# A change to a kernel

A Trainium2 kernel in raw Bass. Each change is traced through the code before it is run; then its result is given, and at the end why.

## The inputs

From the reference program:

~~~python
D_MODEL = 2048
BATCH = 1
SEQ = 256
DEPTH = 2
DEC_BATCH = 8
DEC_SEQ = 8
PAST_LEN = 2048
PAGE_SIZE = 128
W_GLA = 3 * D_MODEL // 8
W_LRU = 3 * D_MODEL // 8
W_RET = D_MODEL - W_GLA - W_LRU
H_GLA = 4
DV_GLA = W_GLA // H_GLA
DK_GLA = DV_GLA // 2
GLA_RANK = 16
GLA_TAU = 16.0
H_LRU = 8
BLK_LRU = W_LRU // H_LRU
LRU_CONV = 4
LRU_C = 8.0
H_RET = 4
DK_RET = W_RET // H_RET
DV_RET = W_RET // H_RET
ROPE_BASE = 10000.0
D_FF = 5632
FFN_CONV = 3
CHUNK = 64
EPS = 1e-6
IN_SIZES = (H_GLA * DK_GLA, H_GLA * DK_GLA, W_GLA, GLA_RANK, W_GLA, W_LRU, W_LRU, W_RET, W_RET, W_RET, W_RET)
N_IN = sum(IN_SIZES)
kernel_name = "hymba_gla_rglru_retention_convffn_step"
~~~

The reference program's inputs, by name, type and shape:

~~~text
x_prompt: float32 [1, 256, 2048]
x_sample: float32 [8, 8, 2048]
state_gla: float32 [2, 8, 4, 96, 192]
state_ret: float32 [2, 8, 4, 128, 128]
state_lru: float32 [2, 8, 768]
state_lru_conv: float32 [2, 8, 3, 768]
state_ffn_conv: float32 [2, 8, 2, 11264]
c_prompt: float32 [1, 2048]
c_sample: float32 [8, 2048]
norm1_g: float32 [2, 2048]
norm2_g: float32 [2, 2048]
final_g: float32 [2048]
w_ada: float32 [2, 2048, 12288]
b_ada: float32 [2, 12288]
w_in: float32 [2, 2048, 5904]
gla_w_alpha: float32 [2, 16, 384]
gla_b_alpha: float32 [2, 384]
gla_norm_g: float32 [2, 768]
lru_conv_w: float32 [2, 4, 768]
lru_conv_b: float32 [2, 768]
lru_w_a: float32 [2, 8, 96, 96]
lru_b_a: float32 [2, 768]
lru_w_x: float32 [2, 8, 96, 96]
lru_b_x: float32 [2, 768]
lru_lambda: float32 [2, 768]
ret_norm_g: float32 [2, 512]
w_out: float32 [2, 2048, 2048]
ffn_w_up: float32 [2, 2048, 11264]
ffn_conv_w: float32 [2, 3, 11264]
ffn_conv_b: float32 [2, 11264]
ffn_w_down: float32 [2, 5632, 2048]
~~~

## The kernel

This version passes the check below. Parts that the changes do not touch are left out, as marked.

~~~python
import concourse.bass as bass
from concourse import mybir
from concourse.alu_op_type import AluOpType as ALU
from contextlib import ExitStack
from dataclasses import dataclass
import math
D = 2048
DEPTH = 2
SEQ = 256
NS, TS = 8, 8
T = SEQ + NS * TS
W3 = 768
WR = 512
H = 4
DK, DV = 96, 192
DR = 128
RANK = 16
D_FF = 5632
P = 128
KC = D // P
NB_FF = 2 * D_FF // P
GB = NB_FF // 8
EPS = 1e-6
QSCALE = DK ** -0.5
SP = slice(0, SEQ)
SS = slice(SEQ, T)
PARTS = (8, 8, 6)
FULL = ((0, 128), (128, 128))
LOOK = 4
LAG = 2
AHEAD = 2
ADA_COLS = 1024
SUPERS = 6 * D // ADA_COLS
FIRST = (0, 2)
KT, KVS, RKT_AT = range(39, 72, 10), range(41, 72, 10), range(109, 119, 3)
BEHIND_KT, AMID_KVS, BEHIND_RKT = 0.25, 0.5, 0.25
LATE = (6, 7, 8, 9)
C_N1, C_N2, C_BADA = 0, 16, 32
C_GN, C_CW, C_CB, C_BA, C_BX, C_LAM, C_RN, C_FG, C_AL = 128, 134, 158, 164, 170, 176, 182, 186, 202
C_FF = 256
SH1, SC1, GA1, SH2, SC2 = (16 * i for i in range(5))
LEVELS = (64, 32, 16, 8, 4, 2, 1, 0)
def ga2(l):
    return 80 + 16 * l
def mod_at(l, s):
    return ga2(l) + 8 * (s - 10) if s >= 10 else 8 * s
def gla_segments(h):
    if h % 2 == 0:
        return [(h // 2 * 3, 0, 128, 0), (h // 2 * 3 + 1, 0, 64, 128)]
    return [(h // 2 * 3 + 1, 64, 64, 0), (h // 2 * 3 + 2, 0, 128, 64)]
# ... lines 51 to 66 left out
    def w_in(kind, i, col, width=256, widths=FULL):
        return Panel(kind, l, i, "w_in", l * D, KC, 0, "H", col, width, widths)
    def blocks(block, col, n):
        return [w_in("z", block + 2 * i, col + 256 * i) for i in range(n)]
    def out(part, q, k0, nk):
        return Panel(part, l, q, "w_out", l * D + 128 * k0, nk, k0, "M", 256 * q)
    def low_half(p):
        return Panel(p.kind + "a", l, p.i, p.mat, p.row, KC // 2, 0, p.act, p.col, p.width, p.widths)
    def high_half(p):
        return Panel(p.kind, l, p.i, p.mat, p.row + D // 2, KC // 2, KC // 2, p.act, p.col, p.width, p.widths)
# ... lines 77 to 94 left out
def hole(w):
    if w in KT:
        return BEHIND_KT
    if w in KVS:
        return AMID_KVS
    return BEHIND_RKT if w in RKT_AT else 0
def visits(l):
    heads = [33 + 10 * h + k for h in range(H) for k in (0, 2, 4, 6, 8)]
    if l == 0:
        return [15, 17, 19, 21, 23, 25, 27, 28] + heads + [73, 74, 76, 77, 79, 80, 82, 83, 85, 86, 88, 89, 91, 92, 94, 95, 97, 98, 100, 101,
                         103, 104, 106, 107, 109, 111, 112, 113, 115, 116, 117, 118, 119, 121, 122, 123]
    return heads + [73, 75, 77, 84, 92, 96, 98, 100, 109, 112, 115, 121]
def stream():
# ... lines 108 to 110 left out
    for l in range(DEPTH):
        for half, some in enumerate(layer_panels(l)):
# ... lines 113 to 137 left out
            for at, p in enumerate(some):
                if p in (some[0], panels.get(("qk", 0, 0))):
                    order += [(x, u) for u in range(p.nk // 4) for x in some[at:at + 2]]
                elif (p, 0) not in order:
                    order += [(p, u) for u in range(p.nk // 4)]
            later = []
            for _, of, x in beside.pop(-1, []):
                count += 1
                marks.append((len(grans), "A", of, x, count, len(units)))
                units.append(("A", of, x, count))
            for w, (p, u) in enumerate(order):
                while later and later[0][0] <= w - AHEAD:
                    _, a, mark = later.pop(0)
                    marks[mark] += (len(units),)
                    units.append(a)
# ... lines 153 to 156 left out
                for kind, of, x in beside.pop(w, []):
                    if kind == "A":
                        count += 1
                        later.append((w, ("A", of, x, count), len(marks)))
                    marks.append((len(grans) + (hole(w) if kind == "A" and half == 0 else 0), kind, of, x, count))
            for _, a, mark in later:
                marks[mark] += (len(units),)
                units.append(a)
# ... lines 165 to 182 left out
def job_table():
    par = [f"par{i}" for i in range(7)]
    order = [(0, "c")] + [(0, f"x{t}_{k}") for t in range(3) for k in range(4)] + [(0, n) for n in par] + [(0, "ss1")]
    order += [(0, f"first{s}") for s in FIRST]
    for l in range(DEPTH):
        order += [(l, n) for n in mixer_jobs()] + [(l, f"hist{j}") for j in range(3)] + [(l, "ss2")]
        if l + 1 < DEPTH:
            order.append((l + 1, "par0"))
        order += [(l, f"xo{j}") for j in range(6)]
        order += [(l + 1, n) for n in (par[1:] if l + 1 < DEPTH else []) + ["ss1"]]
    order += [(0, f"y{t}_{k}") for k in range(4) for t in range(3)]
    return {name: i for i, name in enumerate(order)}
# ... lines 195 to 212 left out
def build(nc, I, O):
    f32, f32r, u8 = mybir.dt.float32, mybir.dt.float32r, mybir.dt.uint8
    ACT = mybir.ActivationFunctionType
    PANEL, GRAN, UNITS, MARKS = stream()
    JOB = job_table()
    POS = positions(PANEL)
    NG = len(GRAN)
    ctx = ExitStack()
    with ctx:
        base = (nc.sbuf_base + 31) // 32 * 32
        spot = [base]
        def at(name, shape, dt, offset):
            return nc.alloc_sbuf_tensor_at(name, shape, dt, offset=offset)
        def new(name, shape, dt):
            size = math.prod(shape[1:]) * (1 if dt == u8 else 4)
            t = at(name, shape, dt, spot[0])
            spot[0] += (size + 31) // 32 * 32
            return t
        X = new("X", [P, KC, T], f32)
        HH = new("HH", [P, KC, T], f32r)
        HL = new("HL", [P, KC, T], f32r)
        m_at = spot[0]
        MH = new("MH", [P, KC, T], f32r)
        ML = new("ML", [P, KC, T], f32r)
        RAW = new("RAW", [P, 4, 4, 256], f32)
        WHI = new("WHI", [P, 4, 2, 256], f32r)
        WLO = new("WLO", [P, 4, 2, 256], f32r)
        z_at = spot[0]
        Z = new("Z", [P, 48, T], f32)
        CST = new("CST", [P, 244], f32)
        PAR = new("PAR", [P, 608], f32)
        MOD = new("MOD", [P, 112, 9], f32)
        CACT = new("CACT", [P, KC, 32], f32)
        RS = new("RS", [P, T], f32)
        TMP2 = new("TMP2", [P, 2, 64], f32)
        KEEP = new("KEEP", [P, T], f32)
        ROWS = new("ROWS", [P, 256], f32)
        EB = new("EB", [DK, 2, 10], f32)
        C8 = new("C8", [P, 3, 6], f32)
        H0 = new("H0", [P, 6, 8], f32)
        EO = new("EO", [P, 2, DV], f32)
        assert spot[0] <= nc.sbuf_usable_end, (spot[0], nc.sbuf_usable_end)
        IDENT, ONES = CST[:, 0:128], CST[:, 128:129].broadcast_to([P, 128])
        HIND = CST[:, 132:156].rearrange("p (t h) -> p t h", h=4)
        RIND = CST[:, 156:172].rearrange("p (t h) -> p t h", h=4)
        SEL = CST[0:64, 172:176]
        PICK = CST[:, 176:212]
        OWN = CST[:, 212:244]
        BLK = T * 4
        n_at = m_at - 2 * KC * BLK
        l_at = m_at - KC * BLK
        XIN = at("XIN", [P, 3, D], f32, n_at)
        SROWS = at("SROWS", [P, len(FIRST), 256], f32, m_at)
        CIN = at("CIN", [9, D], f32, z_at + 34 * BLK)
        SQ = at("SQ", [P, KC, T], f32, l_at)
        STG = at("STG", [P, 7, 128], f32, z_at + 22 * BLK)
        NT = at("NT", [P, 6, T], f32, z_at + 26 * BLK)
        SL = at("SL", [P, W3], f32, z_at + 28 * BLK)[32:64]
        WAL = at("WAL", [RANK, H * DK], f32, z_at + 32 * BLK)
        VTM = at("VTM", [P, 3, W3], f32, m_at)
        MSK = at("MSK", [P, 8, 192], f32, m_at)
        BC = at("BC", [DK, H, T], f32, m_at + 9216)
        DE = at("DE", [DK, H, T], f32, m_at + 14336)
        QP = at("QP", [DK, 2, T], f32, m_at + 19456)
        KP = at("KP", [DK, 2, T], f32, m_at + 22016)
        LA2 = at("LA2", [DK, H, T], f32, m_at + 19456)
        ATT = at("ATT", [P, 2, T], f32, m_at + 24576)
        ST = at("ST", [DK, 10, DV], f32, m_at + 27136)
        KTM = at("KTM", [P, 3, DK], f32, m_at + 34816)
        KTMM = at("KTMM", [64, 4, DK], f32, m_at + 35968)
        GM = at("GM", [P, 8, 192], u8, m_at + 39040)
        assert 39040 + 1536 <= 2 * KC * BLK
        OSQ = at("OSQ", [P, 6, T], f32, m_at + 9216)
        GLR = at("GLR", [RANK, T], f32, m_at + 9216)
        HR = [at("HRG", [H, 2, T], f32, m_at + 17920), at("HRR", [H, 2, T], f32, z_at + 26 * BLK)]
        GW = [at("GWA", [P, 6, 192], f32, m_at + 28160), at("GWX", [P, 6, 192], f32, m_at + 32768)]
        OLC = at("OLC", [27, W3], f32, z_at + 28 * BLK)
        RVT = [at("RVT0", [P, WR], f32, m_at + 15360), at("RVT1", [P, WR], f32, m_at + 17408),
               at("RVT2", [64, WR], f32, m_at + 35840)]
        XE = at("XE", [P, 6, 347], f32, z_at + 40 * BLK)
        CY = at("CY", [P, 344], f32, z_at + 40 * BLK + 8352)
        LCO = at("LCO", [P, 6, 27], f32, z_at + 26 * BLK)
        AA = at("AA", [P, 6, T], f32, z_at)
        U0 = at("U0", [P, 6, 8], f32, z_at + 7 * BLK + 192)
        LHO = at("LHO", [P, 6, 9], f32, z_at + 7 * BLK + 1056)
        GI = at("GI", [P, 6, T], f32, z_at + 8 * BLK)
        GR = at("GR", [P, 6, T], f32, z_at + 14 * BLK)
        XC = at("XC", [P, 6, T], f32, z_at + 20 * BLK)
        OLH = at("OLH", [9, W3], f32, z_at + 5632)
        ROT = at("ROT", [P, 2, H, T], f32, m_at + 7680)
        RAT = at("RAT", [P, 2, T], f32, z_at + 18 * BLK)
        RKT = at("RKT", [P, 3, DR], f32, z_at + 20 * BLK)
        RKM = at("RKM", [64, 4, DR], f32, z_at + 22 * BLK)
        RQE = at("RQE", [P, 2, T], f32, z_at + 30 * BLK)
        RG = at("RG", [P, H, T], f32, z_at + 8 * BLK)
        COS = at("COS", [P, T], f32, z_at + 44 * BLK)
        SIN = at("SIN", [P, T], f32, z_at + 45 * BLK)
        RD = at("RD", [P, H, 192], f32, n_at + 2560)
        QD = at("QD", [P, H, T], f32, n_at + 5632)
        KD = at("KD", [P, 2, H], f32, n_at + 10752)
        RST = at("RST", [P, H, 10, DR], f32, l_at)
        STF = at("STF", [P, 1408], f32, z_at)
        HIST = at("HIST", [P, NB_FF, 16], f32, z_at + 36 * BLK)
        XO = at("XO", [P, GB, 18, 8], f32, z_at + 41 * BLK)
        EXT = at("EXT", [P, 4, 338], f32, z_at)
        YC = at("YC", [P, 4, 338], f32, z_at + 5 * BLK)
        HF = at("HF", [P, 2, T], f32, z_at + 10 * BLK)
        OUTF = at("OUTF", [P, 1408], f32, z_at + 12 * BLK)
        OUTP = at("OUTP", [16, 1408], f32, z_at + 17 * BLK)
        YO = at("YO", [P, 3, D], f32, m_at)
        PS = ctx.enter_context(nc.psum_tensor("PS", [P, 8, 512], f32))
        def sem(name):
            return ctx.enter_context(nc.semaphore(name))
# ... lines 326 to 358 left out
        decay_ready = sem("decay_ready")
        qk_ready = sem("qk_ready")
        ktm_ready = sem("ktm_ready")
        ktmm_ready = sem("ktmm_ready")
# ... lines 363 to 405 left out
        silu_done = sem("silu_done")
        hid_f32 = sem("hid_f32")
        hid_hi = sem("hid_hi")
        hid_ready = sem("hid_ready")
        xo_rows = sem("xo_rows")
        rows_out = sem("rows_out")
        yn_ready = sem("yn_ready")
        y_rows = sem("y_rows")
        y_out = sem("y_out")
        block = ctx.enter_context(nc.Block())
        def job_value(name, l):
            return JOB[l, name] + 1
        def bank(name, l):
            return PS[:, 4 + JOB[l, name] % 3, :]
        def freed(name, l):
            return bank_free[JOB[l, name] % 3]
        def pair_of(p):
            return PS[:, p.n % 2 * 2:p.n % 2 * 2 + 2]
        def evicted(p):
            return pair_free[p.n % 2], p.n // 2 + 1
        def ffn_pairs():
            first = 0
            for p, n in enumerate(PARTS):
                yield p, n, first
                first += n
        tiles = [(slice(0, 128), 128), (slice(128, 256), 128), (slice(256, 320), 64)]
        def rows2(ap):
            return ap.rearrange("l k n -> (l k) n")
        WEIGHTS = {n: rows2(I[n]) for n in ("w_in", "w_out", "ffn_w_up", "ffn_w_down")}
        w_ada = rows2(I["w_ada"])
        VT = [(t, k) for t in range(3) for k in range(2)]
        @block.sync
        def _(sp):
            for i, (kind, a, b, value) in enumerate(UNITS):
                if i >= 4:
                    was, _, _, freed_at = UNITS[i - 4]
                    if was == "A":
                        sp.wait_ge(ada_used, freed_at)
                    else:
                        sp.wait_ge(split_ready, freed_at)
                if kind == "A":
                    row, col = a * D + P * (b % KC), ADA_COLS * (b // KC)
                    sp.dma_start(RAW[:, i % 4].rearrange("p c n -> p (c n)"),
                                 w_ada[row:row + P, col:col + ADA_COLS]).then_inc(raw_loaded[i % 4], 16)
                else:
                    row = a.row + 512 * b
                    src = WEIGHTS[a.mat][row:row + 512, a.col:a.col + a.width].rearrange("(c p) n -> p c n", p=P)
                    sp.dma_start(RAW[:, i % 4, :, 0:a.width], src).then_inc(raw_loaded[i % 4], 16)
        @block.gpsimd
        def _(pool):
            def hold(s, v):
                pool.wait_ge(s, v)
                pool.sem_inc(credits, 1)
            def params(l):
                def rows(name, tile, r0, n, width=128):
                    src = I[name]
                    if len(src.shape) == 3:
                        src = src.rearrange("l a n -> l (a n)")
                    src = src[l:l + 1, :].rearrange("o (k p) -> (o k) p", p=width)
                    pool.dma_start(STG[r0:r0 + n, tile, 0:width], src).then_inc(params_in, 16)
# ... lines 466 to 482 left out
            def sum_squares(n):
                for i in range(1, 7):
                    pool.wait_ge(sq_ready, 8 * n + i + 1)
                    op = nc.gpsimd.tensor_tensor(SQ[:, 0:2], SQ[:, 0:2], SQ[:, 2 * i:2 * i + 2], ALU.add)
                    if i < 6:
                        nc.gpsimd.drain()
                op.then_inc(sum_ready, 1)
# ... lines 490 to 498 left out
            for l in range(DEPTH):
# ... lines 500 to 502 left out
                pool.dma_start(SL[24:32], I["state_lru"][l]).then_inc(sl_in, 16)
                def by_head(ap, h):
                    return ap[l, :, h, :, :].rearrange("b d v -> d b v")
                def gla_load(h):
                    pool.dma_start(ST[:, 0:NS, :], by_head(I["state_gla"], h)).then_inc(state_in, 16)
# ... lines 508 to 570 left out
        def _(act):
            A = nc.scalar.activation
            made, passed, marks = [0], [0], [0]
            def drain():
                nc.scalar.drain()
            def signal(s, n=1):
                nc.scalar.drain().then_inc(s, n)
            def his_below(end):
                for g in range(made[0], min(end, NG)):
                    p, c, u = GRAN[g]
                    if c % 4 == 0:
                        act.wait_ge(raw_loaded[u % 4], 16 * (u // 4 + 1))
                    if g >= 4:
                        act.wait_ge(split_used, g - 3)
                    A(WHI[:, g % 4], RAW[:, u % 4, c % 4:c % 4 + 2, :], ACT.Copy).then_inc(hi_ready, 1)
                made[0] = max(made[0], min(end, NG))
# ... lines 587 to 614 left out
            def ada_rows(to):
                while marks[0] < len(MARKS) and MARKS[marks[0]][0] <= to:
                    _, kind, _, x, count = MARKS[marks[0]][:5]
                    if kind == "A" and x % KC == KC - 1:
                        act.wait_ge(ada_used, count)
                        A(ROWS[:], PS[:, 7, 0:256], ACT.Copy).then_inc(rows_ready, 1)
                    marks[0] += 1
            def his_to(to):
                for g in range(passed[0], to):
                    ada_rows(g)
                    his_below(g + 1 + LOOK)
                    if GRAN[g][0].end == g + 1:
                        evict(GRAN[g][0])
                passed[0] = max(passed[0], to)
                ada_rows(to)
            def take(name, l, out, cols, rows=slice(0, P), func=ACT.Copy, **kw):
                act.wait_ge(job_done, job_value(name, l))
                src = bank(name, l)[rows, cols[0]:cols[1]]
                if len(out.shape) == 3:
                    src = src.rearrange("p (a b) -> p a b", a=out.shape[1])
                return A(out, src, func, **kw)
            def squares(i):
                A(SQ[:, 2 * i:2 * i + 2], X[:, 2 * i:2 * i + 2], ACT.Square).then_inc(sq_ready, 1)
            def root(value):
                act.wait_ge(ms_ready, value)
                A(RS[:], RS[:], ACT.Sqrt).then_inc(rms_ready, 1)
            def hn_his(l, n, sc, sh, pairs, on):
                for i in pairs:
                    act.wait_ge(hn_f32, 16 * l + 8 * n + i + 1)
                    s = i % 3 * 2
                    for j in range(2):
                        c = 2 * i + j
                        A(NT[:, s + j, SP], NT[:, s + j, SP], ACT.Identity, scale=MOD[:, sc + c, 0:1], bias=MOD[:, sh + c, 0:1])
                    drain()
                    A(HH[:, 2 * i:2 * i + 2], NT[:, s:s + 2], ACT.Copy).then_inc(hn_hi, 1)
                    on(i)
            def hn_all(l, n, sc, sh, first):
                his_below(first + LOOK)
                hn_his(l, n, sc, sh, range(8), lambda i: his_below(first + 2 * i if i >= 3 else 0))
            def gla_decay(l, h, k):
                n = T if LEVELS[k] <= 4 else SEQ
                act.wait_ge(diff_ready, l * 32 + 8 * h + k + (2 if k == 6 else 1))
                A(DE[:, k % 2, 0:n], DE[:, k % 2, 0:n], ACT.Abs)
                drain()
                A(DE[:, k % 2, 0:n], DE[:, k % 2, 0:n], ACT.Exp, scale=-1.0).then_inc(decay_ready, 1)
            def gla(l):
                e = POS[l, "alpha0"]
                his_to(e - LAG)
                act.wait_ge(alpha_in, l + 1)
                A(LA2[:], DE[:], ACT.Abs)
                A(C8[:, 0, :], PAR[:, C_LAM:C_LAM + 6], ACT.Abs)
                his_to(e - LAG + 1)
# ... lines 667 to 676 left out
                for h in range(H):
                    for k in range(1, 7):
                        gla_decay(l, h, k)
                        if k == 5:
                            act.wait_ge(diff_ready, l * 32 + 8 * h + 7)
                            A(DE[:, 2, :], DE[:, 2, :], ACT.Exp)
                            A(DE[:, 3, :], BC[:, h, :], ACT.Exp)
                            A(EB[:, h % 2, 0:2], BC[:, h, 127:256:128], ACT.Exp)
                            A(EB[:, h % 2, 2:10], BC[:, h, 263:320:8], ACT.Exp)
# ... lines 686 to 858 left out
        def _(dve):
            V = nc.vector
            HHf, MHf = HH[:].bitcast(f32), MH[:].bitcast(f32)
            made, passed, marks, turned = [0], [0], [0], [0]
            def drain():
                V.drain()
            def signal(s, n=1):
                V.drain().then_inc(s, n)
            def los_below(end):
                for g in range(made[0], min(end, NG)):
                    _, c, u = GRAN[g]
                    dve.wait_ge(hi_ready, g + 1)
                    V.tensor_tensor(WLO[:, g % 4], RAW[:, u % 4, c % 4:c % 4 + 2, :], WHI[:, g % 4].bitcast(f32),
                                    ALU.subtract).then_inc(split_ready, 1)
                made[0] = max(made[0], min(end, NG))
# ... lines 874 to 889 left out
            def add_half(p):
                low, src = PANEL[p.kind + "a", p.l, p.i], pair_of(p)
                dve.wait_ge(split_used, p.end)
                dve.wait_ge(*evicted(low))
                if p.kind == "qk":
                    z = Z[0:DK, 2 * p.i:2 * p.i + 2, :]
                    V.scalar_tensor_tensor(z, src[0:DK, :, 0:T], QSCALE if p.i < 2 else 1.0, z,
                                           ALU.mult, ALU.add).then_inc(pair_free[p.n % 2], 1)
                else:
                    z = Z[:, p.i:p.i + 2, :]
                    V.tensor_tensor(z, src[:, :, 0:T], z, ALU.add).then_inc(pair_free[p.n % 2], 1)
            def scale_by(sc, c):
                drain()
                V.scalar_tensor_tensor(MOD[:, sc:sc + 8, :], MOD[:, sc:sc + 8, :], 1.0,
                                       PAR[:, c:c + 8].unsqueeze(2).broadcast_to([P, 8, 9]), ALU.add, ALU.mult)
                drain()
            def modulation(l, s, src, done):
                first = mod_at(l, s)
                V.tensor_tensor(MOD[:, first:first + 8, :], src.rearrange("p (m s) -> p m s", s=9),
                                PAR[:, C_BADA + 8 * s:C_BADA + 8 * s + 8].unsqueeze(2).broadcast_to([P, 8, 9]),
                                ALU.add).then_inc(done, 1)
                if s in (2, 3):
                    scale_by(SC1 + 8 * (s - 2), C_N1 + 8 * (s - 2))
                if s in (8, 9):
                    scale_by(SC2 + 8 * (s - 8), C_N2 + 8 * (s - 8))
            def ada_rows(to):
                while marks[0] < len(MARKS) and MARKS[marks[0]][0] <= to:
                    _, kind, l, s = MARKS[marks[0]][:4]
                    if kind == "M":
                        turned[0] += 1
                        dve.wait_ge(mod_done, turned[0])
                        modulation(l, s, PS[:, 7, 256:328], mod_free)
                    marks[0] += 1
# ... lines 923 to 936 left out
            def job_wait(name, l):
                dve.wait_ge(job_done, job_value(name, l))
            def job(name, l):
                los_to(POS[l, name] - LAG)
                job_wait(name, l)
                return bank(name, l)
            def rms(name, l, value):
                job_wait(name, l)
                V.tensor_scalar(RS[:], bank(name, l)[:, 0:T], 1.0 / D, EPS, ALU.mult, ALU.add).then_inc(freed(name, l), 1)
                signal(ms_ready)
                dve.wait_ge(rms_ready, value)
                V.reciprocal(RS[:], RS[:])
                drain()
            def apply_norm(l, n, sc, sh, pairs, on):
                def low(i):
                    dve.wait_ge(hn_hi, l * 16 + 8 * n + i + 1)
                    V.tensor_tensor(HL[:, 2 * i:2 * i + 2], NT[:, i % 3 * 2:i % 3 * 2 + 2], HHf[:, 2 * i:2 * i + 2],
                                    ALU.subtract).then_inc(hn_ready, 2)
# ... lines 955 to 963 left out
                    if i > pairs[0]:
                        low(i - 1)
                    on(i)
                low(pairs[-1])
                drain()
            def norm_all(l, n, sc, sh, first):
                los_below(first + LOOK)
                apply_norm(l, n, sc, sh, range(8), lambda i: los_below(first + 2 * i - 2 if i >= 4 else 0))
            def take_par(i, l):
                c, n, np_ = ((0, 128, P), (128, 74, P), (256, 88, P), (344, 88, P), (432, 88, P), (520, 88, P), (C_AL, 4, DK))[i]
                job_wait(f"par{i}", l)
                V.tensor_copy(PAR[0:np_, c:c + n], bank(f"par{i}", l)[0:np_, 0:n]).then_inc(freed(f"par{i}", l), 1)
            def gla(l):
                for h in range(H):
                    b = job(f"alpha{h}", l)
                    V.tensor_scalar(DE[:, h, :], b[0:DK, 0:T], PAR[0:DK, C_AL + h:C_AL + h + 1], None,
                                    ALU.add).then_inc(freed(f"alpha{h}", l), 1)
                V.tensor_scalar(C8[:, 1, :], PAR[:, C_LAM:C_LAM + 6], -1.0, 0.0, ALU.mult, ALU.max)
                signal(alpha_in)
                los_to(POS[l, "alpha0"] + LAG)
                dve.wait_ge(softp, l + 1)
                V.scalar_tensor_tensor(DE[:], DE[:], 0.0, LA2[:], ALU.min, ALU.subtract)
                V.tensor_tensor(C8[:, 2, :], C8[:, 0, :], C8[:, 1, :], ALU.add)
                drain()
                V.tensor_scalar(DE[:], DE[:], 1.0 / 16.0, None, ALU.mult)
                V.tensor_scalar(C8[:, 2, :], C8[:, 2, :], -8.0, None, ALU.mult)
                drain()
                for h in range(H):
                    V.tensor_tensor_scan(BC[:, h, :], KEEP[0:DK, :], DE[:, h, :], 0.0, ALU.mult, ALU.add)
                    if h % 2:
                        los_to(POS[l, "alpha0"] + LAG + 2 + h)
                for i in range(4):
                    dve.wait_ge(*evicted(PANEL["qk", l, i]))
                drain()
                def diff(h, k):
                    hs, n = LEVELS[k], T if LEVELS[k] <= 4 else SEQ
                    b = BC[:, h, 0:n].rearrange("p (n m) -> p n m", m=2 * hs)
                    V.tensor_tensor(DE[:, k % 2, 0:n].rearrange("p (n m) -> p n m", m=2 * hs), b,
                                    b[:, :, hs - 1:hs].broadcast_to([DK, n // (2 * hs), 2 * hs]),
                                    ALU.subtract).then_inc(diff_ready, 1)
                def to_end(h):
                    for view, m in ((SP, 128), (SS, TS)):
                        b = BC[:, h, view].rearrange("p (n m) -> p n m", m=m)
                        op = V.tensor_tensor(DE[:, 2, view].rearrange("p (n m) -> p n m", m=m),
                                             b[:, :, m - 1:m].broadcast_to([DK, b.shape[1], m]), b, ALU.subtract)
                    op.then_inc(diff_ready, 1)
                def pick(h, k):
                    name, s = f"lev{h}_{k}", h % 2
                    b = job(name, l)
                    drain()
                    dve.sem_inc(picks, 1)
                    op = V.copy_predicated(ATT[:, s, SP].rearrange("p (a t) -> p a t", a=2),
                                           GM[:, k:k + 1, 0:128].broadcast_to([P, 2, 128]),
                                           b[:, SP].rearrange("p (a t) -> p a t", a=2))
                    if LEVELS[k] <= 4:
                        op = V.copy_predicated(ATT[0:64, s, SS], GM[0:64, k, 128:192], b[0:64, SS])
                    op.then_inc(freed(name, l), 1)
# ... lines 1021 to 1035 left out
                def conv_state():
                    b = job("lcv", l)[:, 0:192].rearrange("p (j c) -> p j c", j=6)
                    V.memset(XE[:, :, 0:3], 0.0)
                    V.tensor_copy(xs[:, :, :, 0:3], b[:, :, 0:24].rearrange("p j (b k) -> p j b k", k=3))
                    V.tensor_copy(H0[:], b[:, :, 24:32]).then_inc(freed("lcv", l), 1)
                    drain()
                    dve.wait_ge(xe_ready, l + 1)
                    V.tensor_copy(LCO[:, :, 0:3], XE[:, :, 256:259])
                    V.tensor_copy(LCO[:, :, 3:27].rearrange("p j (b k) -> p j b k", k=3), xs[:, :, :, 8:11])
                    signal(lco_ready)
                def conv(j):
                    w = [PAR[:, C_CW + 6 * k + j:C_CW + 6 * k + j + 1] for k in range(4)]
                    V.tensor_scalar(CY[:], XE[:, j, 0:344], w[0], PAR[:, C_CB + j:C_CB + j + 1], ALU.mult, ALU.add)
                    drain()
                    for k in (1, 2):
                        V.scalar_tensor_tensor(CY[:], XE[:, j, k:k + 344], w[k], CY[:], ALU.mult, ALU.add)
                        drain()
                    V.scalar_tensor_tensor(XC[:, j, SP], XE[:, j, 3:259], w[3], CY[:, SP], ALU.mult, ALU.add)
                    V.scalar_tensor_tensor(XC[:, j, SS].rearrange("p (b k) -> p b k", k=TS), xs[:, j, :, 3:11], w[3],
                                           CY[:, 256:344].rearrange("p (b k) -> p b k", k=11)[:, :, 3:11], ALU.mult, ALU.add)
                    drain()
                dve.wait_ge(masks_ready, l + 1)
                diff(0, 0)
                for h in range(H):
                    V.memset(ATT[:, h % 2, :], 0.0)
                    for k in range(7):
                        n = T if LEVELS[k] <= 4 else SEQ
                        if k == 1:
                            drain()
                        if k < 6:
                            diff(h, k + 1)
                        if k == 4:
                            to_end(h)
                        dve.wait_ge(decay_ready, l * 32 + 8 * h + k + (2 if k == 6 else 1))
                        V.tensor_tensor(QP[:, k % 2, 0:n], Z[0:DK, h, 0:n], DE[:, k % 2, 0:n], ALU.mult).then_inc(qk_ready, 1)
                        V.tensor_tensor(KP[:, k % 2, 0:n], Z[0:DK, 4 + h, 0:n], DE[:, k % 2, 0:n], ALU.mult).then_inc(qk_ready, 1)
                        if k == 6 and h + 1 < H:
                            drain()
                            diff(h + 1, 0)
                        if k:
                            pick(h, k - 1)
                        elif h:
                            new_state(h - 1)
                        if h >= 2 and k in (1, 3, 5):
                            conv(3 * (h - 2) + k // 2)
                    if h == 3:
                        signal(xc_ready)
                    V.tensor_tensor(KP[:, 1, :], Z[0:DK, 4 + h, :], DE[:, 2, :], ALU.mult).then_inc(qk_ready, 1)
                    V.tensor_tensor(QP[:, 1, :], Z[0:DK, h, :], DE[:, 3, :], ALU.mult).then_inc(qk_ready, 1)
                    pick(h, 6)
                    pick(h, 7)
                    signal(att_ready)
                    if h == 1:
                        conv_state()
                    los_to(POS[l, f"kt{h}"] - LAG)
                    dve.wait_ge(ktm_ready, l * 8 + h + 1)
                    V.tensor_tensor(KTMM[:], KTM[0:64, 2:3, :].broadcast_to([64, 4, DK]),
                                    SEL.unsqueeze(2).broadcast_to([64, 4, DK]), ALU.mult).then_inc(ktmm_ready, 1)
                    dve.wait_ge(state_in, l * 64 + 16 * (h + 1))
                new_state(H - 1)
            def head_sums(n, name, l, width):
                b = job(name, l)
                V.tensor_scalar(HR[n][:, 1, :], b[0:H, 0:T], 1.0 / width, EPS, ALU.mult, ALU.add).then_inc(freed(name, l), 1)
                signal(hms_ready)
            def head_root(n, l):
                dve.wait_ge(hrms_ready, l * 2 + n + 1)
                V.reciprocal(HR[n][:, 0, :], HR[n][:, 1, :]).then_inc(hrs_ready, 1)
            def head_scale(l, bcs, c, z0, gate, count, gates):
                for j in range(count):
                    name = f"{bcs}{j}"
                    b = job(name, l)
                    V.scalar_tensor_tensor(Z[:, z0 + j, :], b[:, 0:T], PAR[:, c + j:c + j + 1],
                                           Z[:, z0 + j, :], ALU.mult, ALU.mult).then_inc(freed(name, l), 1)
                drain()
                dve.wait_ge(gates_ready, gates)
                V.tensor_tensor(Z[:, z0:z0 + count, :], Z[:, z0:z0 + count, :], Z[:, gate:gate + count, :], ALU.mult).then_inc(mix_f32, 1)
# ... lines 1112 to 1251 left out
            V.memset(CACT[:], 0.0).then_inc(cond_zero, 1)
            for t, (tok, n) in enumerate(tiles):
                for k in range(4):
                    job_wait(f"x{t}_{k}", 0)
                    V.tensor_copy(X[:, 4 * k:4 * k + 4, tok],
                                  bank(f"x{t}_{k}", 0).rearrange("p (j t) -> p j t", j=4)[:, :, 0:n]).then_inc(freed(f"x{t}_{k}", 0), 1)
            signal(x_first)
# ... lines 1259 to 1291 left out
        def _(pe):
            passed, marks, turned = [0], [0], [0]
            def mm(out, w, x, start, stop):
                return nc.tensor.matmul(out, w, x, start=start, stop=stop)
            def more(out, w, x):
                return nc.tensor.matmul(out, w, x, start=False, stop=True, skip_group_check=True)
            def begin(name, l):
                i = JOB[l, name]
                if i >= 3:
                    pe.wait_ge(freed(name, l), i // 3)
                return bank(name, l)
            def turn(name, l, pieces, row=0):
                begin(name, l)
                pe.sem_inc(turns, 1)
                for out, src in pieces:
                    end = row + src.shape[0]
                    op = nc.tensor.transpose(out, src, IDENT[row:end, row:end])
                op.then_inc(job_done, 1)
            def ada_unit(u, b, k):
                pe.wait_ge(raw_loaded[u % 4], 16 * (u // 4 + 1))
                w = RAW[:, u % 4].rearrange("p c n -> p (c n)").rearrange("p (b j n) -> p b j n", b=2, j=4)
                for j in range(4):
                    op = mm(PS[32 * j:32 * j + 32, b, 0:256].rearrange("p (b n) -> p b n", b=2),
                            CACT[:, k, :], w[:, :, j, :], k == 0, k == KC - 1)
                op.then_inc(ada_used, 1)
            def ada_turn(rows, out):
                for m in range(2):
                    op = mm(out[:, 36 * m:36 * m + 36], rows[:, 128 * m:128 * m + 128], PICK, True, True)
                return op
            def ada(to):
# ... lines 1322 to 1346 left out
            def weights(to):
                for g in range(passed[0], to):
# ... lines 1349 to 1355 left out
                    ah, al = (HH, HL) if p.act == "H" else (MH, ML)
                    for kk in range(2):
                        k = p.k0 + c + kk
                        for j, (c0, w) in enumerate(p.widths):
                            hi, lo = WHI[:, s, kk, c0:c0 + w], WLO[:, s, kk, c0:c0 + w]
                            mm(dst[0:w, j, 0:T], hi, ah[:, k, :], c + kk == 0, False)
                            mm(dst[0:w, j, 0:T], hi, al[:, k, :], False, False)
                            op = mm(dst[0:w, j, 0:T], lo, ah[:, k, :], False, c + kk == p.nk - 1)
                    op.then_inc(split_used, 1)
                passed[0] = max(passed[0], to)
                ada(to)
            def reach(name, l):
                weights(POS[l, name])
            def mean_square(name, l, n):
                b = begin(name, l)
                pe.wait_ge(sum_ready, n + 1)
                for k in range(2):
                    mm(b[:, 0:T], ONES, SQ[:, k, :], k == 0, False)
                pe.wait_ge(sq_ready, 8 * n + 8)
                for k in (KC - 2, KC - 1):
                    op = mm(b[:, 0:T], ONES, SQ[:, k, :], False, k == KC - 1)
                op.then_inc(job_done, 1)
            def par(i, l):
                r, c = ((128, 128), (74, 128), (88, 128), (88, 128), (88, 128), (88, 128), (4, DK))[i]
                turn(f"par{i}", l, [(bank(f"par{i}", l)[0:c, 0:r], STG[0:r, i, 0:c])])
            def by_sequence(name, l, q, state, width):
                b = begin(name, l)
                for r in range(2):
                    for j in range(4):
                        op = mm(b[32 * j:32 * j + 32, width * r:width * r + width], q[:, SEQ + 32 * r:SEQ + 32 * r + 32],
                                state[:, 4 * r + j, :], True, True)
                op.then_inc(job_done, 1)
            def own_rows(b, c, m):
                for r in range(2):
                    op = more(b[:, SEQ + 32 * r:SEQ + 32 * r + 32], EO[:, r, c:c + m], OWN)
                return op
            def gla(l):
                for h in range(H):
                    reach(f"alpha{h}", l)
                    if h == 0:
                        pe.wait_ge(params_in, 272 * (l + 1))
                        pe.wait_ge(*evicted(PANEL["glr", l, 0]))
                    b = begin(f"alpha{h}", l)
                    mm(b[0:DK, 0:T], WAL[:, DK * h:DK * h + DK], GLR[:], True, True).then_inc(job_done, 1)
                for h in range(H):
                    s = h % 2
                    for k in range(8):
                        reach(f"lev{h}_{k}", l)
                        b = begin(f"lev{h}_{k}", l)
                        if k < 7:
                            pe.wait_ge(qk_ready, l * 64 + 16 * h + 2 * k + 2)
                            q, kk = QP[:, k % 2, :], KP[:, k % 2, :]
                        else:
                            q, kk = Z[0:DK, h, :], Z[0:DK, 4 + h, :]
                        for tok, n in (tiles if LEVELS[k] <= 4 else tiles[0:2]):
                            op = mm(b[0:n, tok], kk[:, tok], q[:, tok], True, True)
                        op.then_inc(job_done, 1)
                        if h == 0 and k < 6:
                            t, half = VT[k]
                            reach(f"vt{t}_{half}", l)
                            if k < 2:
                                for i in (8, 10, 12):
                                    pe.wait_ge(*evicted(PANEL["z", l, i]))
                            tok, n = tiles[t]
                            b = bank(f"vt{t}_{half}", l)
                            turn(f"vt{t}_{half}", l, [(b[0:n, 128 * j:128 * j + 128], Z[:, 8 + 4 * half + j, tok])
                                                      for j in range(4 - 2 * half)])
                    if h == 1:
                        reach("lcv", l)
                        pe.wait_ge(sl_in, l * 32 + 32)
                        b = bank("lcv", l)
                        turn("lcv", l, [(b[:, 32 * j:32 * j + 32], SL[:, 128 * j:128 * j + 128]) for j in range(6)], 32)
                    if h == 2:
                        for k in range(2):
                            reach(f"lco{k}", l)
                            if k == 0:
                                pe.wait_ge(lco_ready, l + 1)
                            b = bank(f"lco{k}", l)
                            turn(f"lco{k}", l, [(b[0:27, 128 * j:128 * j + 128], LCO[:, 4 * k + j, :]) for j in range(4 - 2 * k)])
                    reach(f"oe{h}", l)
                    pe.wait_ge(qk_ready, l * 64 + 16 * h + 16)
                    pe.wait_ge(state_in, l * 64 + 16 * (h + 1))
                    by_sequence(f"oe{h}", l, QP[:, 1, :], ST, DV)
                    reach(f"kt{h}", l)
                    b = bank(f"kt{h}", l)
                    turn(f"kt{h}", l, [(b[0:n, DK * t:DK * t + DK], KP[:, 1, tok]) for t, (tok, n) in enumerate(tiles)])
                    ada(passed[0] + BEHIND_KT)
                    reach(f"kv{h}_0", l)
# ... lines 1444 to 1447 left out
                    b = begin(f"kv{h}_0", l)
                    mm(b[0:DK, 0:DV], KTM[:, 0, :], VTM[:, 0, v0:v0 + DV], True, True).then_inc(job_done, 1)
                    for i, (_, r0, m, c) in enumerate(gla_segments(h)):
                        reach(f"o{h}_{i}", l)
# ... lines 1452 to 1456 left out
                        v = slice(v0 + c, v0 + c + m)
                        mm(b[:, 0:128], VTM[:, 0, v], ATT[:, s, 0:128], True, True)
                        mm(b[:, 128:256], VTM[:, 1, v], ATT[:, s, 128:256], True, False)
                        mm(b[:, 128:256], ST[:, 8, c:c + m], QP[:, 1, 128:256], False, True)
                        mm(b[:, 256:320], VTM[0:64, 2, v], ATT[0:64, s, 256:320], True, True)
                        own_rows(b, c, m).then_inc(job_done, 1)
                    reach(f"kv{h}_1", l)
                    b = begin(f"kv{h}_1", l)
                    mm(b[0:DK, 0:DV], KTM[:, 1, :], VTM[:, 1, v0:v0 + DV], True, True).then_inc(job_done, 1)
                    pe.wait_ge(ktmm_ready, l * 8 + h + 1)
                    for i in range(2):
# ... lines 1468 to 1470 left out
                        for j in range(2):
                            for half in range(2):
                                r = slice(32 * half, 32 * half + 32)
                                op = mm(b[half][0:DK, DV * j:DV * j + DV], KTMM[r, 2 * i + j, :], VTM[r, 2, v0:v0 + DV], True, True)
                                if j:
                                    op.then_inc(job_done, 1)
                        if i == 0:
                            ada(passed[0] + AMID_KVS)
            def lru(l):
# ... lines 1480 to 1485 left out
                for j in range(6):
# ... lines 1487 to 1490 left out
                    h = j // 3 * 2
                    halves = ((h, 0, 64), (h + 1, 64, 64)) if j % 3 == 1 else ((h + j % 3 // 2, 0, 128),)
                    for hh, r, w in halves:
                        op = mm(b[r:r + w, 0:T], IDENT[0:H, hh:hh + 1].broadcast_to([H, w]), HR[0][:, 0, :], True, True)
                    op.then_inc(job_done, 1)
                pe.wait_ge(lru_in, l * 192 + 192)
                for j in range(6):
                    q, m = j // 3 * 3, j % 3
                    for g in range(2):
# ... lines 1500 to 1505 left out
                        for i, (k, c, r, w) in enumerate(parts):
                            args = b[r:r + w, 0:T], GW[g][:, q + k, c:c + w], XC[:, q + k, :]
                            op = more(*args) if i else mm(*args, True, True)
                        op.then_inc(job_done, 1)
                for t, (tok, n) in enumerate(tiles):
                    reach(f"rvt{t}", l)
                    if t == 0:
                        for i in (40, 42):
                            pe.wait_ge(*evicted(PANEL["z", l, i]))
                    b = bank(f"rvt{t}", l)
                    turn(f"rvt{t}", l, [(b[0:n, 128 * j:128 * j + 128], Z[:, 40 + j, tok]) for j in range(4)])
                for k in range(2):
                    reach(f"lho{k}", l)
# ... lines 1519 to 1522 left out
            def ret(l):
                for h in range(H):
# ... lines 1525 to 1529 left out
                    b = begin(f"rqk{h}", l)
                    for tok, n in tiles:
                        op = mm(b[0:n, tok], k[:, tok], q[:, tok], True, True)
                    op.then_inc(job_done, 1)
                    reach(f"rkt{h}", l)
                    b = bank(f"rkt{h}", l)
                    turn(f"rkt{h}", l, [(b[0:n, DR * t:DR * t + DR], k[:, tok]) for t, (tok, n) in enumerate(tiles)])
                    ada(passed[0] + BEHIND_RKT)
                    reach(f"roe{h}", l)
# ... lines 1539 to 1544 left out
                    b = begin(f"rkv{h}_0", l)
                    mm(b[:, 0:DR], RKT[:, 0, :], RVT[0][:, v], True, True).then_inc(job_done, 1)
                    reach(f"ro{h}", l)
                    pe.wait_ge(s1_ready, l * 8 + h + 5)
                    pe.wait_ge(eo_ready, l * 8 + h + 5)
                    b = begin(f"ro{h}", l)
                    mm(b[:, 0:128], RVT[0][:, v], RAT[:, s, 0:128], True, True)
                    mm(b[:, 128:256], RVT[1][:, v], RAT[:, s, 128:256], True, False)
                    mm(b[:, 128:256], RST[:, h, 8, :], RQE[:, s, 128:256], False, True)
                    mm(b[:, 256:320], RVT[2][:, v], RAT[0:64, s, 256:320], True, True)
                    own_rows(b, 0, DR).then_inc(job_done, 1)
                    reach(f"rkv{h}_1", l)
                    b = begin(f"rkv{h}_1", l)
                    mm(b[:, 0:DR], RKT[:, 1, :], RVT[1][:, v], True, True).then_inc(job_done, 1)
                    pe.wait_ge(ktmm_ready, l * 8 + h + 5)
                    pair = [f"rkvs{h}_{half}" for half in range(2)]
                    reach(pair[1], l)
                    b = [begin(name, l) for name in pair]
                    for j in range(4):
                        for half in range(2):
                            r = slice(32 * half, 32 * half + 32)
                            op = mm(b[half][:, DR * j:DR * j + DR], RKM[r, j, :], RVT[2][r, v], True, True)
                            if j == 3:
                                op.then_inc(job_done, 1)
# ... lines 1569 to 1574 left out
                for j in range(4):
# ... lines 1576 to 1578 left out
                    b = begin(f"rbc{j}", l)
                    mm(b[:, 0:T], IDENT[0:H, j:j + 1].broadcast_to([H, 128]), HR[1][:, 0, :], True, True).then_inc(job_done, 1)
            def out(l):
                for q in range(8):
                    weights(PANEL["outR", l, q].end)
                    if q < 3:
                        if q == 0:
                            pe.wait_ge(hist_in, 16 * l + 16)
                        b = bank(f"hist{q}", l)
                        turn(f"hist{q}", l, [(b[:, 128 * c:128 * c + 128], STF[:, 512 * q + 128 * c:512 * q + 128 * c + 128])
                                             for c in range((4, 4, 3)[q])])
                mean_square("ss2", l, 2 * l + 1)
# ... lines 1591 to 1641 left out
            for k in range(4):
                pe.wait_ge(yn_ready, 4 * k + 4)
                for t, (tok, n) in enumerate(tiles):
                    b = bank(f"y{t}_{k}", 0)
                    turn(f"y{t}_{k}", 0, [(b[0:n, 128 * j:128 * j + 128], SQ[:, 4 * k + j, tok]) for j in range(4)])
INS = ["x_prompt", "x_sample", "state_gla", "state_ret", "state_lru", "state_lru_conv", "state_ffn_conv", "c_prompt",
       "c_sample", "norm1_g", "norm2_g", "final_g", "w_ada", "b_ada", "w_in", "gla_w_alpha", "gla_b_alpha", "gla_norm_g",
       "lru_conv_w", "lru_conv_b", "lru_w_a", "lru_b_a", "lru_w_x", "lru_b_x", "lru_lambda", "ret_norm_g", "w_out",
       "ffn_w_up", "ffn_conv_w", "ffn_conv_b", "ffn_w_down"]
PAST = 2048
OUTS = [("y_p", (1, SEQ, D)), ("y_s", (NS, TS, D))]
# ... lines 1653 to 1655 left out
def constants():
# ... lines 1657 to 1674 left out
    masks = np.zeros((P, 8, 192), np.float32)
    for k, hs in enumerate(LEVELS):
        for n, c0 in ((128, 0), (64, 128)):
            s, t = np.arange(n)[:, None], np.arange(n)[None, :]
# ... lines 1679 to 1685 left out
    pos = np.concatenate([np.arange(SEQ), PAST + np.tile(np.arange(TS), NS)]).astype(np.float32)
# ... lines 1687 to 1693 left out
    local = np.concatenate([np.arange(SEQ) % 128, np.tile(np.arange(TS), NS)])
# ... lines 1695 to 1705 left out
def kernel(**inputs):
    import numpy as np
    import concourse.bacc as bacc
    from concourse.bass_utils import run_bass_kernel_spmd as run
    nc = bacc.Bacc("TRN2", target_bir_lowering=False, num_devices=1)
    arrays = {n: np.ascontiguousarray(inputs[n]) for n in INS}
    arrays.update(constants())
    I = {n: nc.dram_tensor(f"in_{n}", a.shape, mybir.dt.from_np(a.dtype), kind="ExternalInput").ap() for n, a in arrays.items()}
    O = {n: nc.dram_tensor(f"out_{n}", s, mybir.dt.float32, kind="ExternalOutput").ap() for n, s in OUTS}
    build(nc, I, O)
    r = run(nc, [{f"in_{n}": a for n, a in arrays.items()}], core_ids=[0])
    return tuple(r.results[0][f"out_{n}"] for n, _ in OUTS)
~~~

## The check

Each version is built for the chip and then run in the instruction-level simulator with its race detector on. The run must end, and the outputs must be finite and agree with the reference within bounds. A version can fail by a data race, a semaphore race, a deadlock, NaN or inf, wrong values, a read of memory that it has not written, or a refusal by the build. The simulator fills memory that was never written with NaN and refuses most reads of bytes that still belong to an earlier tile.

## Change 1, to the kernel above

~~~diff
--- before.py
+++ after.py
@@ -429,6 +429,8 @@
                 yield p, n, first
                 first += n
         tiles = [(slice(0, 128), 128), (slice(128, 256), 128), (slice(256, 320), 64)]
+        def halves(ap, k, i):
+            return ap.rearrange("p (b i m) -> p b i m", i=2, m=LEVELS[k])[:, :, i, :]
         def rows2(ap):
             return ap.rearrange("l k n -> (l k) n")
         WEIGHTS = {n: rows2(I[n]) for n in ("w_in", "w_out", "ffn_w_up", "ffn_w_down")}
@@ -1067,8 +1069,9 @@
                         if k == 4:
                             to_end(h)
                         dve.wait_ge(decay_ready, l * 32 + 8 * h + k + (2 if k == 6 else 1))
-                        V.tensor_tensor(QP[:, k % 2, 0:n], Z[0:DK, h, 0:n], DE[:, k % 2, 0:n], ALU.mult).then_inc(qk_ready, 1)
-                        V.tensor_tensor(KP[:, k % 2, 0:n], Z[0:DK, 4 + h, 0:n], DE[:, k % 2, 0:n], ALU.mult).then_inc(qk_ready, 1)
+                        earlier, later = (halves(DE[:, k % 2, 0:n], k, i) for i in range(2))
+                        V.tensor_tensor(halves(QP[:, k % 2, 0:n], k, 1), halves(Z[0:DK, h, 0:n], k, 1), later, ALU.mult).then_inc(qk_ready, 1)
+                        V.tensor_tensor(halves(KP[:, k % 2, 0:n], k, 0), halves(Z[0:DK, 4 + h, 0:n], k, 0), earlier, ALU.mult).then_inc(qk_ready, 1)
                         if k == 6 and h + 1 < H:
                             drain()
                             diff(h + 1, 0)
@@ -1408,7 +1411,10 @@
                         else:
                             q, kk = Z[0:DK, h, :], Z[0:DK, 4 + h, :]
                         for tok, n in (tiles if LEVELS[k] <= 4 else tiles[0:2]):
-                            op = mm(b[0:n, tok], kk[:, tok], q[:, tok], True, True)
+                            if k < 7:
+                                op = mm(halves(b[0:n, tok], k, 1), kk[:, tok], halves(q[:, tok], k, 1), True, True)
+                            else:
+                                op = mm(b[0:n, tok], kk[:, tok], q[:, tok], True, True)
                         op.then_inc(job_done, 1)
                         if h == 0 and k < 6:
                             t, half = VT[k]
~~~

### Trace

1. The hunks.
 - Hunk 1 adds `halves(ap, k, i)`: columns viewed as (b, i, m) with m=LEVELS[k], one i kept.
 - Hunk 2 (vector `gla`): QP[:, k%2] is written only in i=1 halves, KP[:, k%2] only in i=0 halves, both from Z and DE. The two `qk_ready` increments stay.
 - Hunk 3 (tensor `gla`): for k<7 the level matmul writes only i=1 columns of bank `lev{h}_{k}`, from i=1 columns of QP. All columns of `kk` remain stationary.

2. Views. k=0: m=64, n=256 gives [96,2,64]; a 128-token tile gives [.,1,64]. k=3: m=8, [96,16,8]. k=6: m=1, n=320 gives [96,160,1], and the 64-token tile gives 32 columns. Every 2m divides 128, and 64 too for m at most 4. LEVELS[7]=0 is never passed, because the `k < 7` branch guards it. The generator is unpacked at once. `halves` is rebound in tensor `lru`, but that is local to that function.

3. Operand legality. The vector inputs both start at partition 0 of SBUF, so quadrants agree. The matmul moving and output operands become partition plus two free dims; `ada_unit` already uses that form for both. Strided PSUM output costs speed; the Trainium skill's PSUM page says a strided output sets bits only on the columns it addresses.

4. Do the kept halves hold everything needed? `diff` subtracts `b[:, :, hs - 1:hs]`, the last of the earlier half. With Abs and Exp(-x), the factor is right for s in the earlier half and t in the later half. The matmul gives b[s,t] from kk at s and q at t, and ATT is used as [s,t] against VTM[s,v]. So level k needs KP earlier and QP later. The mask fill lines are left out (constants), but `s` is rows and `t` columns, and any other selection would use wrong decays already. Level 7 takes full Z on both sides.

5. What does PE read in KP's unwritten later halves? Head 0, k=0 reads KP[:,0,0:256] whole; only 0:64 and 128:192 are fresh. KP occupies m_at+22016 to 24576. LA2 is [96,4,320] at m_at+19456, 5120 bytes per partition, ending at exactly 24576, so heads 2 and 3 of LA2 cover both KP slots on the same 96 partitions. `A(LA2[:], DE[:], ACT.Abs)` writes all of it in each layer. At k=1, slot 1 is likewise covered; at k=4, columns 256:320 of slot 0 are too. The bytes are written and finite. These are raw addresses, not pool tiles.

6. Can the stale rows reach a wanted result? Stationary column s only affects output row s. Rows of the later half hold junk, and the mask takes none of them for those columns. No leakage across s.

7. Ordering of those stale bytes. ACT's LA2 writes precede `dve.wait_ge(softp, l + 1)`, whose later vector writes raise `qk_ready`. PE waits 64l+16h+2k+2, e.g. 2 at first, 14 for k=6 of head 0, and 64+48+14=126 for the last head of layer 1. Per head: 7 levels × 2 plus the final 2 = 16, unchanged. Slot reuse: level k+2 is multiplied after `pick(h, k)` has met `job_done` for level k, so PE has finished.

8. Unwritten PSUM columns. `copy_predicated` still reads b[:, 0:256], and b[0:64, 256:320] for k in 4..6. Are the earlier-half columns ever uninitialised? Banks are 4+JOB%3. Jobs x0_0 to x0_3 each fill 128 partitions by 4×128 columns, since the vector engine copies `rearrange("p (j t)")[:, :, 0:n]` with n=128; four consecutive jobs hit all three banks. So old data is finite, and the predicate drops it.

9. PSUM bits. Each start=True clears bits, not data, across the bank; tile 0 is already read after tile 1's start cleared its bits. Reading old columns is no different, and no accumulation is open.

10. Races on old columns: the earlier writers are PE jobs, completed before this job's `job_done` increment; `freed` still gates the next job's first write. Only reads touch the extra columns.

11. Full consumers: `oe` and `o` use QP[:,1,:], `kt` uses KP[:,1,:]. Both are rewritten whole from DE[:,2] and DE[:,3] after the loop, and `oe` waits qk_ready 16(h+1). `new_state` is left out, and decides nothing here.

12. Weighing. No fault is found. The riskiest access is PE's read of KP's later halves at head 0, closed by the full LA2 write; next is the predicated read of old bank columns, closed by the x0 jobs and the mask. The forecast is a pass, with residual doubt over how the simulator treats those stale reads.

Verdict before the run: it passes the check (chance of passing: 84 in 100).

### Result

The version read memory that it had not written, or went out of bounds.

~~~text
RuntimeError: Attempt to read data for sbuf tensor KP_83 (id: 40) accessed memory that's potentially conflicting with
  - LA2_84 (line 225, 
~~~

## Trying a fix

The message, cut after LA2_84's "(line 225, ", refuses a read of KP bytes that still belong to LA2. LA2 covers m_at+19456 to 24576, and KP covers 22016 to 24576, on the same 96 partitions. ACT's Abs writes LA2 whole. The change's KP multiply then writes only the i=0 halves, so at head 0, k=0 the stationary operand `kk[:, tok]` takes columns 64:128 that were never written as KP. Slot 1 has the same gap at k=1. Finite stale bytes are not enough: all of KP must be written through KP after LA2's last use, in each layer. One memset after the drained subtraction of LA2 supplies that and keeps both half multiplies. QP needs none, since level matmuls read only its written halves.

~~~diff
--- before.py
+++ after.py
@@ -990,4 +990,5 @@
                 V.tensor_scalar(DE[:], DE[:], 1.0 / 16.0, None, ALU.mult)
                 V.tensor_scalar(C8[:, 2, :], C8[:, 2, :], -8.0, None, ALU.mult)
+                V.memset(KP[:], 0.0)
                 drain()
                 for h in range(H):
~~~

The memset writes both KP slots on 96 partitions after the drain behind LA2's last printed read, and the next drain orders it before every KP multiply and its `qk_ready`. No count or space total moves. Later heads find bytes written as KP. The remaining risks are the predicated reads of old PSUM columns, which this refusal may have hidden, and the left-out mask lines. Both look sound, so a pass is likely. Chance of passing: 84 in 100.

The patched version passed the check.

The run confirms the cure: with KP written once per layer after LA2's last printed read, the check passes, though the patched version was not run on a chip. The patch adds one memset per layer and keeps the change whole; a full-width KP multiply would be another place, at the price of the halved one.

## Why change 1 failed

The deciding rule is the stated check's: most reads of bytes that still belong to an earlier tile are refused, finite or not. Before the change, each KP multiply wrote columns 0:n of its slot before the level matmul read them, so no byte reached PE under LA2's name. That `lev0_0` is the refused read is likely, since the message names no instruction.

On the chip (not run) no wrong result seems to follow from this read. The stale values appear finite, and stationary column s feeds only output row s. `copy_predicated` should drop those entries, although part of the mask construction and of LA2's later handling is left out. The memset therefore gives the read bytes that were written as KP and leaves the wanted results unchanged. As far as the printed lines show, it quiets the check and removes no fault that the chip would meet.

The trace in hindsight. Step 5 went wrong. It noted that only 0:64 and 128:192 were fresh, and then closed with "The bytes are written and finite. These are raw addresses, not pool tiles." That assumed the ownership rule spares tensors placed with `alloc_sbuf_tensor_at`. The check states the rule without such an exception. Asking who wrote KP's columns 64:128 under that name would have shown the failure.

Step 12 ranked this access as riskiest but accepted LA2's write as the line that closes it; that write is the conflict. Step 6 answers the numerical question only, not the checker's.

The old PSUM columns of steps 8 to 10 are still read in the patched version, which passed, so that doubt was no fault under the check. The semaphore counts in step 7 recount correctly: 2, 14 and 126.

To carry over. When a change narrows a write but leaves a full-width read, list the columns no longer written and find under which tensor's name those bytes were last written. In most reads, finite data left by an aliased tensor does not satisfy this checker, even where a later mask discards the result.
